# A change to a kernel

A Trainium2 kernel in Tile for eight cores. Each change is traced through the code before it is run; then its result is given, and at the end why.

## The inputs

From the reference program:

~~~python
D_MODEL = 2048
BATCH = 1
SEQ = 512
DEPTH = 1
CHUNK = 64
N_META = 16
D_RWKV = 1024
RWKV_HEAD = 64
N_RWKV_HEADS = D_RWKV // RWKV_HEAD
D_DECAY_LORA = 64
D_AAA_LORA = 64
D_CONV = 1024
CONV_GROUP = 64
CONV_WIDTH = 3
RMS_EPS = 1e-6
LNX_EPS = 64e-5
RW_COLS = 4 * D_RWKV + D_DECAY_LORA + D_AAA_LORA
CV_COLS = 4 * D_CONV
IN_COLS = RW_COLS + CV_COLS
D_MIX = D_RWKV + D_CONV
kernel_name = "hymba_rwkv7_shortconv_block"
_drawn_inputs = setup_float32
def setup_float32(seed: int = 0) -> dict:
    key = jax.random.key(0)
    ks = jax.random.split(key, 20)
    f32 = jnp.float32
    x = jax.random.normal(ks[0], (BATCH, SEQ, D_MODEL), f32)
    meta_tokens = jax.random.normal(ks[1], (N_META, D_MODEL), f32)
    norm_in_g = 1.0 + 0.05 * jax.random.normal(ks[2], (DEPTH, D_MODEL), f32)
    w_in = jax.random.normal(ks[3], (DEPTH, D_MODEL, IN_COLS), f32) * D_MODEL ** -0.5
    mu_shift = jax.random.uniform(ks[4], (DEPTH, RW_COLS), f32)
    w0 = jax.random.uniform(ks[5], (DEPTH, D_RWKV), f32, minval=-6.0, maxval=1.0)
    w_lora_up = jax.random.normal(ks[6], (DEPTH, D_DECAY_LORA, D_RWKV), f32) * D_DECAY_LORA ** -0.5
    a0 = 0.1 * jax.random.normal(ks[7], (DEPTH, D_RWKV), f32)
    a_lora_up = jax.random.normal(ks[8], (DEPTH, D_AAA_LORA, D_RWKV), f32) * D_AAA_LORA ** -0.5
    k_k = 0.85 + 0.05 * jax.random.normal(ks[9], (DEPTH, D_RWKV), f32)
    k_a = 1.0 + 0.05 * jax.random.normal(ks[10], (DEPTH, D_RWKV), f32)
    r_k = 0.1 * jax.random.normal(ks[11], (DEPTH, N_RWKV_HEADS, RWKV_HEAD), f32)
    lnx_g = 1.0 + 0.05 * jax.random.normal(ks[12], (DEPTH, D_RWKV), f32)
    lnx_b = 0.01 * jax.random.normal(ks[13], (DEPTH, D_RWKV), f32)
    conv_w = jax.random.normal(ks[14], (DEPTH, CONV_WIDTH, D_CONV), f32) * CONV_WIDTH ** -0.5
    w_out = jax.random.normal(ks[15], (DEPTH, D_MIX, D_MODEL), f32) * D_MIX ** -0.5
    norm_f_g = 1.0 + 0.05 * jax.random.normal(ks[16], (D_MODEL,), f32)
    return {"x": x, "meta_tokens": meta_tokens, "norm_in_g": norm_in_g, "w_in": w_in,
            "mu_shift": mu_shift, "w0": w0, "w_lora_up": w_lora_up, "a0": a0,
            "a_lora_up": a_lora_up, "k_k": k_k, "k_a": k_a, "r_k": r_k,
            "lnx_g": lnx_g, "lnx_b": lnx_b, "conv_w": conv_w, "w_out": w_out,
            "norm_f_g": norm_f_g}
def setup_float32(seed=0):
    import zlib
    import numpy as np
    out = dict(_drawn_inputs(seed))
    spreads = {}
    factors = {'w_lora_up': 3.754,
     'a0': 5.063,
     'k_k': 12.272,
     'k_a': 3.761,
     'lnx_g': 3.981,
     'lnx_b': 28.445}
    for name, (base, spread) in spreads.items():
        noise = np.random.default_rng([zlib.crc32(name.encode()), seed]).standard_normal(out[name].shape)
        drawn = base * np.exp(spread * noise) if base else spread * noise
        out[name] = __import__('jax').numpy.asarray(drawn.astype(out[name].dtype))
    for name, factor in factors.items():
        out[name] = (out[name] * factor).astype(out[name].dtype)
    return out
def setup_inputs():
    return {k: jnp.asarray(v).astype(jnp.bfloat16) for k, v in setup_float32(0).items()}
~~~

## The kernel

This version passes the check below.

~~~python
import numpy as np
import ml_dtypes
from concourse import mybir
import concourse.bass as bass
from concourse.libnrt import PhysicalAddress, get_dma_mask_from_physical
SH = ("core_a", "core_b", "hbm")
GROUPS = [list(range(8))]
BF = mybir.dt.bfloat16
F32 = mybir.dt.float32
AF = mybir.ActivationFunctionType
ALU = mybir.AluOpType
L, NM, D = 528, 16, 2048
HL = 264
def input_shard_spec():
    return {
        "w0": (None, SH), "a0": (None, SH), "k_k": (None, SH), "k_a": (None, SH),
        "r_k": (None, SH, None), "lnx_g": (None, SH), "lnx_b": (None, SH),
        "conv_w": (None, None, SH), "w_lora_up": (None, None, SH), "a_lora_up": (None, None, SH),
        "w_out": (None, None, SH), "norm_f_g": (SH,),
    }
def _consts():
    c = {}
    i64 = np.zeros((128, 64)); cen = np.zeros((128, 64)); mn = np.zeros((128, 128)); mb = np.zeros((128, 64)); mi = np.zeros((128, 64))
    t = np.arange(64)
    for h in range(2):
        for s in range(64):
            p = 64 * h + s
            i64[p, s] = 1
            cen[p, :] = -1.0 / 64
            cen[p, s] += 1
            mn[p, :64] = -1.0 * (t < s); mn[p, 64:] = -1.0 * (s < t)
            mb[p] = s < t
            mi[p] = s <= t
    c["i64"] = i64; c["cen"] = cen; c["mn"] = mn; c["mb"] = mb; c["mi"] = mi
    bo = np.zeros((128, 128)); bo[:64, :64] = 1; bo[64:, 64:] = 1
    c["bones"] = bo; c["bmean"] = bo / 64
    off, cur = {}, 0
    for k, v in c.items():
        off[k] = (cur, v.shape[1]); cur += v.shape[1]
    return np.concatenate(list(c.values()), 1), off
def _select():
    s = np.zeros((8, 82, 66 + 32))
    for r in range(8):
        for t in range(66):
            s[r, t if (r or t >= 16) else 66 + t, t] = 1
        s[r, :32, 66:] = np.eye(32)
    return s.reshape(8 * 82, 98)
def _peer(arm, r):
    node_base = arm.logical - arm.logical % 8
    for q in range(8):
        pa = PhysicalAddress.from_phys(arm.pa.host_device_id * 8 + q, node_id=arm.node_id_4)
        if pa.to_logical() == node_base + r:
            return pa
def kernel(tc, ins, outs):
    nc = tc.nc
    V, S, P, T = nc.vector, nc.scalar, nc.gpsimd, nc.tensor
    pid = nc.partition_id()
    out = outs[0]
    x, meta, w_in = ins["x"][0], ins["meta_tokens"], ins["w_in"][0]
    cst, off = _consts()
    cdram = nc.inline_tensor(cst.astype(ml_dtypes.bfloat16), name="cst_tab")
    sdram = nc.inline_tensor(_select().astype(ml_dtypes.bfloat16), name="sel_tab")
    from contextlib import ExitStack
    with ExitStack() as es:
        sb = es.enter_context(tc.sbuf_pool(name="sb", bufs=1))
        wk = es.enter_context(tc.sbuf_pool(name="wk", bufs=2))
        pp = es.enter_context(tc.psum_pool(name="pp", bufs=2))
        pr = es.enter_context(tc.psum_pool(name="pr", bufs=1))
        def tl(name, shape, dt=BF):
            return sb.tile(shape, dt, name=name)
        def pslot(name, shape, dt=F32):
            return pp.tile(shape, dt, name=name, tag="pp")
        xm = tl("xm", [82, D])
        sel = tl("sel", [82, 98])
        prg = tl("prg", [16, 128])
        prow = tl("prow", [16, 128])
        ct = tl("ct", [128, cst.shape[1]])
        C = {k: ct[:, o:o + n] for k, (o, n) in off.items()}
        dma = nc.sync.dma_start
        dma(out=xm[16:66, :], in_=x[bass.ds(pid * 66, 50), :])
        before = nc.s_assert_within(pid * 66 - ((pid + 7) >> 3) * 16, 0, 446, skip_runtime_bounds_check_because="66 r - 16 for r in 1..7, 0 for r = 0")
        dma(out=xm[0:16, :], in_=x[bass.ds(before, 16), :])
        dma(out=xm[66:82, :], in_=meta[:, :])
        dma(out=sel[:], in_=sdram[bass.ds(pid * 82, 82), :])
        dma(out=prg[:], in_=ins["norm_in_g"][0].rearrange("(k c) -> k c", c=128))
        wv = w_in.rearrange("(k p) c -> p k c", p=128)
        order = ["lo", "k", "v", "r", "g", "hc", "Cg", "gc", "Bg"]
        colbase = {"r": 0, "k": 1024, "v": 2048, "g": 3072, "Bg": 4224, "Cg": 5248, "hc": 6272, "gc": 7296}
        wt = {}
        def loadw(j):
            wt[j] = wk.tile([128, 16, 128], BF, name=f"w_{j}", tag="w", bufs=5)
            dma(out=wt[j][:], in_=wv[:, :, 4096:4224] if j == "lo" else wv[:, :, bass.ds(pid * 128 + colbase[j], 128)])
        loadw("lo")
        dma(out=ct[:], in_=cdram[:, :])
        V.memset(prow[:], 0.0)
        dma(out=prow[4:5, :], in_=ins["mu_shift"][:, 4096:4224])
        for j, nm in enumerate(["w0", "a0"]):
            dma(out=prow[5 + j:6 + j, :], in_=ins[nm][:, :])
        lup = tl("lup", [128, 128])
        dma(out=lup[0:64, :], in_=ins["w_lora_up"][0])
        loadw("k")
        dma(out=lup[64:128, :], in_=ins["a_lora_up"][0])
        dma(out=prow[0:4, :], in_=ins["mu_shift"][0, 0:4096].rearrange("(j c) -> j c", j=4)[:, bass.ds(pid * 128, 128)])
        for j, nm in enumerate(["k_k", "k_a"]):
            dma(out=prow[7 + j:8 + j, :], in_=ins[nm][:, :])
        dma(out=prow[9:10, :], in_=ins["r_k"][:].rearrange("a h n -> a (h n)"))
        dma(out=prow[10:11, :], in_=ins["lnx_g"][:, :])
        loadw("v")
        dma(out=prow[11:12, :], in_=ins["lnx_b"][:, :])
        dma(out=prow[12:15, :], in_=ins["conv_w"][0])
        for j in order[3:]:
            loadw(j)
        wo = tl("wo", [128, 16, 256])
        dma(out=wo[:], in_=ins["w_out"][0].rearrange("(k p) c -> p k c", p=128))
        xres = tl("xres", [128, 4, 256])
        dma(out=xres[:], in_=x.rearrange("(i p) c -> p i c", p=128)[:, :, bass.ds(pid * 256, 256)])
        gf = tl("gf", [128, 256])
        dma(out=gf[:], in_=ins["norm_f_g"][:].unsqueeze(0).to_broadcast([128, 256]))
        mine = tl("mine", [128, 16, 66])
        agh = [tl(f"agh{j}", [128, 8, 4, 66]) for j in range(4)]
        zsb = tl("zsb", [128, 66]); agz = tl("agz", [128, 8, 66])
        mix, ag = {}, {}
        MK = [("c", 0), ("c", 1), ("r", 0), ("r", 1)]
        for b, hf in MK:
            mix[b, hf] = tl(f"mix{b}{hf}", [128, 256])
            ag[b, hf] = tl(f"ag{b}{hf}", [128, 8, 256])
        gb = tl("gb", [128, 4, 8, 258], mybir.dt.uint16)
        gbB, gbF = gb[:].bitcast(BF), gb[:].bitcast(F32)
        cc = es.enter_context(tc.collective(replica_groups=GROUPS, sems=13,
                                            shared_outs=[t[:] for t in agh] + [agz[:]] + [ag[k][:] for k in MK] + [gb[:]]))
        sem = dict(zip(["h0", "h1", "h2", "h3", "z"] + MK + [0, 1, 2, 3], cc.sems))
        def gather(key, dst, src):
            inc = cc.remote_dma_broadcast_einops(dst, src, remote_sem=sem[key], repeat="R p f -> S p R f")
            cc.wait_inc(sem[key], inc, acquire=[dst])
        epsb = tl("epsb", [128, 3], F32)
        V.memset(epsb[:, 0:1], 1e-6)
        V.memset(epsb[:, 1:2], 64e-5)
        V.memset(epsb[:, 2:3], 12.0 * float(np.log(2.0)))
        eps_in, eps_ln, b_kk = epsb[:, 0:1], epsb[:, 1:2], epsb[:, 2:3]
        dum = tl("dum", [128, 1], F32)
        S.activation(dum[:], epsb[:, 0:1], AF.Ln)
        smask = tl("smask", [128, L])
        P.memset(smask[:], 1.0)
        P.memset(smask[:, 0:1], 0.0)
        P.memset(smask[:, 16:L:64], 0.0)
        P.memset(gbF, 0.0)
        ss = tl("ss", [82, 2], F32)
        junk = tl("junk", [128, 2, 1024])
        S.activation(junk[0:82, 0], xm[:, 0:1024], AF.Square, accum_out=ss[:, 0:1])
        V.scalar_tensor_tensor(junk[0:82, 1], in0=xm[:, 1024:2048], scalar=1.0, in1=xm[:, 1024:2048], op0=ALU.mult, op1=ALU.mult, accum_out=ss[:, 1:2])
        sbias = tl("sbias", [82, 1], F32)
        V.tensor_scalar(sbias[:], ss[:, 1:2], 1.0 / D, 1e-6, op0=ALU.mult, op1=ALU.add)
        rs = tl("rs", [82, 1], F32)
        S.activation(rs[:], ss[:, 0:1], AF.Ln, scale=1.0 / D, bias=sbias[:])
        S.activation(rs[:], rs[:], AF.Exp, scale=-0.5)
        dh = tl("dh", [82, 66]); dl = tl("dl", [82, 66])
        V.tensor_scalar(dh[:], sel[:, 0:66], rs[:], None, op0=ALU.mult)
        V.scalar_tensor_tensor(dl[:], in0=sel[:, 0:66], scalar=rs[:], in1=dh[:], op0=ALU.mult, op1=ALU.subtract)
        psg = pslot("psg", [128, 16], BF)
        T.transpose(psg[:], prg[:], sel[0:16, 66:82])
        gin = tl("gin", [128, 16], F32)
        V.tensor_copy(gin[:], psg[:])
        for j in range(4):
            pt = pr.tile([128, 4, 66], F32, name="xp", tag=["a1", "b1", "a2", "b2"][j])
            for kk in range(4):
                k = 4 * j + kk
                T.matmul(pt[:, kk], lhsT=xm[:, 128 * k:128 * k + 128], rhs=dh[:], start=True, stop=False)
                T.matmul(pt[:, kk], lhsT=xm[:, 128 * k:128 * k + 128], rhs=dl[:], start=False, stop=True)
            if j != 1:
                V.tensor_tensor(mine[:, 4 * j:4 * j + 4], in0=pt[:], in1=gin[:, 4 * j:4 * j + 4].unsqueeze(2).to_broadcast([128, 4, 66]), op=ALU.mult)
            else:
                for kk in range(4):
                    S.activation(mine[:, 4 * j + kk], pt[:, kk], AF.Copy, scale=gin[:, 4 * j + kk:4 * j + kk + 1])
            gather(f"h{j}", agh[j][:].rearrange("p r k t -> p r (k t)"), mine[:, 4 * j:4 * j + 4].rearrange("p k t -> p (k t)"))
        pz = pslot("pz", [128, 66])
        for k in range(16):
            T.matmul(pz[:], lhsT=wt["lo"][:, k, :], rhs=mine[:, k], start=k == 0, stop=k == 15)
        S.activation(zsb[:], pz[:], AF.Copy)
        gather("z", agz[:], zsb[:])
        agzf = agz[:].rearrange("p r t -> p (r t)")
        prm = tl("prm", [128, 16], F32)
        pst = pslot("pst", [128, 16], BF)
        T.transpose(pst[:], prow[:], sel[0:16, 66:82])
        V.tensor_copy(prm[:], pst[:])
        col = lambda j: prm[:, j:j + 1]
        mu1 = tl("mu1", [128, 5], F32)
        V.tensor_scalar(mu1[:], prm[:, 0:5], -1.0, 1.0, op0=ALU.mult, op1=ALU.add)
        hw = tl("hw", [128, 4], F32)
        V.tensor_scalar(hw[:], prm[:, 5:9], 0.5, None, op0=ALU.mult)
        ka1 = tl("ka1", [128, 1], F32)
        V.tensor_scalar(ka1[:], prm[:, 8:9], -0.5, 1.0, op0=ALU.mult, op1=ALU.add)
        cwh = tl("cwh", [128, 3], F32)
        V.tensor_scalar(cwh[:], prm[:, 12:15], 0.5, None, op0=ALU.mult)
        h2 = lambda ap: ap.rearrange("p (a b) -> p a b", a=2)
        def proj(j):
            ps = pslot("psp", [128, 2, 512])
            for k in range(16):
                for a in range(2):
                    T.matmul(ps[:, a, 0:HL].rearrange("p (r t) -> p r t", r=4), lhsT=wt[j][:, k, :], rhs=agh[k // 4][:, 4 * a:4 * a + 4, k % 4, :],
                             start=k == 0, stop=k == 15)
            return ps[:, :, 0:HL]
        def shift(j, src, mi):
            t1 = wk.tile([128, L + 2], BF, name="t1")
            V.memset(t1[:, 0:1], 0.0)
            S.activation(h2(t1[:, 1:L + 1]), src, AF.Copy, scale=col(mi))
            o = tl(f"p_{j}", [128, L])
            V.scalar_tensor_tensor(h2(o[:]), in0=src, scalar=mu1[:, mi:mi + 1], in1=h2(t1[:, 0:L]), op0=ALU.mult, op1=ALU.add)
            return o
        lo = shift("lo", h2(agzf), 4)
        tw = tl("tw", [64, L])
        S.activation(tw[:], lo[0:64, :], AF.Tanh)
        def up(rows, src):
            ps = pslot("psp", [128, 2, 512])
            for a in range(2):
                T.matmul(ps[:, a, 0:HL], lhsT=lup[rows, :], rhs=src[:, a * HL:(a + 1) * HL], start=True, stop=True)
            return ps[:, :, 0:HL]
        zw = up(slice(0, 64), tw[:])
        th = tl("th", [128, L], F32)
        S.activation(h2(th[:]), zw, AF.Tanh, scale=0.5, bias=hw[:, 0:1])
        za = up(slice(64, 128), lo[64:128, :])
        tha = tl("tha", [128, L])
        S.activation(h2(tha[:]), za, AF.Tanh, scale=0.5, bias=hw[:, 1:2])
        c5 = float(0.5 * np.exp(-0.5))
        lw = tl("lw", [128, L], F32)
        V.tensor_scalar(lw[:], th[:], -c5, -c5, op0=ALU.mult, op1=ALU.add)
        cum = tl("cum", [128, L], F32)
        V.tensor_tensor_scan(cum[:], smask[:], lw[:], 0.0, op0=ALU.mult, op1=ALU.add)
        Pb = tl("Pb", [128, L + 2])
        V.memset(Pb[:, 0:1], 1.0)
        S.activation(Pb[:, 1:L + 1], cum[:], AF.Exp)
        Pn = tl("Pn", [128, L])
        S.activation(Pn[:], cum[:], AF.Exp, scale=-1.0)
        PC = tl("PC", [128, 9], F32)
        S.activation(PC[:], cum[:, 15:L:64], AF.Exp)
        kPe = tl("kPe", [128, L])
        V.tensor_scalar(kPe[:], Pb[:, 0:L], col(7), None, op0=ALU.mult)
        V.tensor_copy(kPe[:, 16:L:64], col(7).to_broadcast([128, 8]))
        aa = tl("aa", [128, L]); fk = tl("fk", [128, L]); kaP = tl("kaP", [128, L]); fkP = tl("fkP", [128, L])
        V.tensor_scalar(aa[:], tha[:], 0.5, 0.5, op0=ALU.mult, op1=ALU.add)
        V.scalar_tensor_tensor(kaP[:], in0=aa[:], scalar=col(7), in1=Pn[:], op0=ALU.mult, op1=ALU.mult)
        V.tensor_scalar(fk[:], tha[:], hw[:, 3:4], ka1[:], op0=ALU.mult, op1=ALU.add)
        V.tensor_tensor(fkP[:], in0=fk[:], in1=Pn[:], op=ALU.mult)
        kt = shift("k", proj("k"), 1)
        sq = tl("sq", [128, L])
        S.activation(sq[:], kt[:], AF.Square, scale=col(7))
        n2 = pslot("n2", [128, 2, 512])
        for a in range(2):
            T.matmul(n2[:, a, 0:HL], lhsT=C["bones"], rhs=sq[:, a * HL:(a + 1) * HL], start=True, stop=True)
        n2s = tl("n2s", [128, L], F32)
        V.tensor_scalar(h2(n2s[:]), n2[:, :, 0:HL], 1e-24, None, op0=ALU.max)
        S.activation(n2s[:], n2s[:], AF.Ln, scale=float(2.0 ** 24))
        ri = tl("ri", [128, L])
        S.activation(ri[:], n2s[:], AF.Exp, scale=-0.5, bias=b_kk)
        kr = tl("kr", [128, L])
        V.tensor_tensor(kr[:], in0=kt[:], in1=ri[:], op=ALU.mult)
        al = tl("al", [128, L]); be = tl("be", [128, L]); ka = tl("ka", [128, L])
        V.tensor_tensor(al[:], in0=kr[:], in1=kPe[:], op=ALU.mult)
        V.tensor_tensor(be[:], in0=kr[:], in1=kaP[:], op=ALU.mult)
        V.tensor_tensor(ka[:], in0=kt[:], in1=fkP[:], op=ALU.mult)
        hs = lambda h, n: slice(64 * h, 64 * h + n)
        class Grp:
            def __init__(g, gi, t0, n, c, tags):
                g.gi, g.t0, g.n, g.c, g.tags = gi, t0, n, c, tags
                g.ci = {0: 0, 1: 1, 2: 5}[gi]
                g.steps = 3 if gi == 2 else n
                g.rows = [hs(0, c), hs(1, c)] if c < 64 else [slice(0, 128)]
            def t(g, q):
                return slice(g.t0 + q * g.c, g.t0 + (q + 1) * g.c)
            def ps(g, nm, shape, w):
                return pr.tile(shape, F32, name=nm, tag=g.tags[w])
            def sbt(g, nm, shape, bufs=1):
                return wk.tile(shape, BF, name=f"{nm}_{g.gi}", bufs=bufs)
            def each(g, fn):
                for q in range(g.n):
                    for h in range(2):
                        fn(q, hs(h, g.c), hs(h, 64))
            def inverse(g):
                n, c = g.n, g.c
                pN = g.ps("pN", [128, 2, n, c], 0)
                def f(q, o, ch):
                    T.matmul(pN[o, 0, q], lhsT=al[ch, g.t(q)], rhs=be[ch, g.t(q)], start=True, stop=True)
                    T.matmul(pN[o, 1, q], lhsT=be[ch, g.t(q)], rhs=al[ch, g.t(q)], start=True, stop=True)
                g.each(f)
                PQ = g.sbt("PQ", [128, 2, n, c], 2)
                mn = C["mn"].rearrange("p (a b) -> p a b", a=2)
                for rw in g.rows:
                    m = rw.stop - rw.start
                    V.tensor_tensor(PQ[rw], in0=pN[rw], in1=mn[rw, :, 0:c].unsqueeze(2).to_broadcast([m, 2, n, c]), op=ALU.mult)
                yield
                pB = g.ps("pB", [128, n, c], 1)
                g.each(lambda q, o, ch: T.matmul(pB[o, q], lhsT=ka[ch, g.t(q)], rhs=al[ch, g.t(q)], start=True, stop=True))
                g.B3 = g.sbt("B3", [128, n, c])
                R = g.sbt("R", [128, n, c], 2)
                for rw in g.rows:
                    m = rw.stop - rw.start
                    V.tensor_tensor(R[rw], in0=PQ[rw, 1], in1=C["i64"][rw, 0:c].unsqueeze(1).to_broadcast([m, n, c]), op=ALU.add)
                    V.tensor_tensor(g.B3[rw], in0=pB[rw], in1=C["mb"][rw, 0:c].unsqueeze(1).to_broadcast([m, n, c]), op=ALU.mult)
                g.tr = g.sbt("tr", [128, 4, n, 64])
                p4 = pslot("p4", [128, 3, n, 64] if n == 4 else [128, 3, n, 64])
                for w, src in enumerate([al, be, ka]):
                    g.each(lambda q, o, ch: T.matmul(p4[o, w, q], lhsT=src[ch, g.t(q)], rhs=C["i64"][ch, :], start=True, stop=True))
                for rw in g.rows:
                    S.activation(g.tr[rw, 0:3], p4[rw], AF.Copy)
                yield
                m_ = 2
                while m_ < c:
                    kk = 2 if 2 * m_ < c else 1
                    pn = g.ps("pn", [128, 2, n, c], 0)
                    def f(q, o, ch):
                        T.matmul(pn[o, 0, q], lhsT=PQ[o, 1, q], rhs=PQ[o, 0, q], start=True, stop=True)
                        if kk == 2:
                            T.matmul(pn[o, 1, q], lhsT=PQ[o, 0, q], rhs=PQ[o, 1, q], start=True, stop=True)
                    g.each(f)
                    PQ = g.sbt("PQ", [128, 2, n, c], 2)
                    for rw in g.rows:
                        S.activation(PQ[rw, 0:kk], pn[rw, 0:kk], AF.Copy)
                    pR = g.ps("pR", [128, n, c], 1)
                    g.each(lambda q, o, ch: T.matmul(pR[o, q], lhsT=PQ[o, 0, q], rhs=R[o, q], start=True, stop=True))
                    Rn = g.sbt("R", [128, n, c], 2)
                    for rw in g.rows:
                        V.tensor_tensor(Rn[rw], in0=pR[rw], in1=R[rw], op=ALU.add)
                    R = Rn
                    m_ *= 2
                    yield
                g.R = R
            def values(g):
                n, c = g.n, g.c
                pv = pslot("pv", [128, 2, 512])
                tv = pv[:, 0, 0:n * 64].rearrange("p (a b) -> p a b", a=n)
                lv = pv[:, 1, 0:n * 64].rearrange("p (a b) -> p a b", a=n)
                g.each(lambda q, o, ch: T.matmul(tv[o, q], lhsT=v_[ch, g.t(q)], rhs=C["cen"][ch, :], start=True, stop=True))
                for rw in g.rows:
                    S.activation(g.tr[rw, 3], tv[rw], AF.Copy)
                LV = g.sbt("LV", [128, n, 64])
                g.each(lambda q, o, ch: T.matmul(lv[o, q], lhsT=g.B3[o, q], rhs=g.tr[o, 3, q], start=True, stop=True))
                for rw in g.rows:
                    S.activation(LV[rw], lv[rw], AF.Copy)
                yield
                pw = g.ps("pw", [128, 2, n, 64], 0)
                def f(q, o, ch):
                    T.matmul(pw[o, 0, q], lhsT=g.R[o, q], rhs=g.tr[o, 0, q], start=True, stop=True)
                    T.matmul(pw[o, 1, q], lhsT=g.R[o, q], rhs=LV[o, q], start=True, stop=True)
                g.each(f)
                g.WU = g.sbt("WU", [128, 2, n, 64])
                for rw in g.rows:
                    V.tensor_scalar(g.WU[rw, 0], pw[rw, 0], -1.0, None, op0=ALU.mult)
                    S.activation(g.WU[rw, 1], pw[rw, 1], AF.Copy, scale=-1.0)
                yield
                if g.gi:
                    pg = g.ps("pg", [128, n, 64], 1)
                    g.each(lambda q, o, ch: T.matmul(pg[ch, q], lhsT=g.WU[o, 0, q], rhs=g.tr[o, 1, q], start=True, stop=True))
                    g.GT = g.sbt("GT", [128, n, 64])
                    V.tensor_tensor(g.GT[:], in0=pg[:], in1=C["i64"].unsqueeze(1).to_broadcast([128, n, 64]), op=ALU.add)
                g.pS = g.ps("pS", [128, n, 64], 0)
                def f(q, o, ch):
                    if q == g.steps:
                        return
                    T.matmul(g.pS[ch, q], lhsT=g.tr[o, 2, q], rhs=g.tr[o, 3, q], start=True, stop=False)
                    T.matmul(g.pS[ch, q], lhsT=g.tr[o, 1, q], rhs=g.WU[o, 1, q], start=False, stop=True)
                g.each(f)
                g.Dp = wk.tile([128, n, 64], F32, name=f"Dp_{g.gi}", bufs=1)
                V.tensor_tensor(g.Dp[:, 0:g.steps], in0=g.pS[:, 0:g.steps], in1=PC[:, g.ci:g.ci + g.steps].unsqueeze(2).to_broadcast([128, g.steps, 64]), op=ALU.mult)
                yield
            def chain(g, Sp, ci):
                g.S = [Sp]
                for q in range(g.steps):
                    Sn = tl(f"S{ci + q}", [128, 64])
                    if Sp is None:
                        V.tensor_copy(Sn[:], g.Dp[:, q])
                    else:
                        pc = g.ps("pc", [128, 64], 0)
                        for h in range(2):
                            ch = hs(h, 64)
                            T.matmul(pc[ch], lhsT=g.GT[ch, q], rhs=Sp[ch], start=True, stop=True)
                        V.scalar_tensor_tensor(Sn[:], in0=pc[:], scalar=PC[:, ci + q:ci + q + 1], in1=g.Dp[:, q], op0=ALU.mult, op1=ALU.add)
                    Sp = Sn
                    g.S.append(Sp)
                return Sp
            def outputs(g):
                n, c = g.n, g.c
                pX = g.ps("pX", [128, 2, n, c], 1)
                def f(q, o, ch):
                    T.matmul(pX[o, 0, q], lhsT=ka[ch, g.t(q)], rhs=rho[ch, g.t(q)], start=True, stop=True)
                    T.matmul(pX[o, 1, q], lhsT=be[ch, g.t(q)], rhs=rho[ch, g.t(q)], start=True, stop=True)
                g.each(f)
                X = g.sbt("X", [128, 2, n, c])
                V.tensor_tensor(X[:], in0=pX[:], in1=C["mi"].unsqueeze(1).unsqueeze(1).to_broadcast([128, 2, n, c]), op=ALU.mult)
                yield
                pq = g.ps("pq", [128, n, c], 1)
                def f(q, o, ch):
                    T.matmul(pq[ch, q], lhsT=g.WU[o, 0, q], rhs=X[o, 1, q], start=True, stop=True)
                g.each(f)
                Q = g.sbt("Q", [128, n, c])
                V.tensor_tensor(Q[:], in0=pq[:], in1=rho[:, g.t0:g.t0 + n * c].rearrange("p (a b) -> p a b", a=n), op=ALU.add)
                yield
                g.py = g.ps("py", [128, n, c], 1)
                def f(q, o, ch):
                    T.matmul(g.py[ch, q], lhsT=g.tr[o, 3, q], rhs=X[o, 0, q], start=q == 0, stop=False)
                    T.matmul(g.py[ch, q], lhsT=g.WU[o, 1, q], rhs=X[o, 1, q], start=False, stop=False)
                    T.matmul(g.py[ch, q], lhsT=g.S[q][ch], rhs=Q[ch, q], start=False, stop=q == n - 1)
                g.each(f)
                yield
        def lockstep(*gens):
            gens = list(gens)
            while gens:
                gens = [g for g in gens if next(g, 0) != 0]
        g0 = Grp(0, 0, 1, 16, ("a2", "b2")); g1 = Grp(1, 16, 4, 64, ("a1", "b1")); g2 = Grp(2, 272, 4, 64, ("a2", "b2"))
        lockstep(g0.inverse(), g1.inverse(), g2.inverse())
        v_ = shift("v", proj("v"), 2)
        lockstep(g0.values(), g1.values(), g2.values())
        S0 = g0.chain(None, 0)
        S1 = g1.chain(S0, 1)
        g2.chain(S1, 5)
        r_ = shift("r", proj("r"), 0)
        rho = tl("rho", [128, L])
        V.tensor_tensor(rho[:], in0=r_[:], in1=Pb[:, 1:L + 1], op=ALU.mult)
        kp = tl("kp", [128, L]); rk1 = tl("rk1", [128, 512])
        P.tensor_tensor(kp[:], in0=kt[:], in1=fk[:], op=ALU.mult)
        lockstep(g1.outputs(), g2.outputs())
        ysq = tl("ysq", [128, 512]); ysb = tl("ysb", [128, 512])
        for hf, g in enumerate((g1, g2)):
            sl = slice(256 * hf, 256 * hf + 256)
            S.activation(ysq[:, sl], g.py[:].rearrange("p a b -> p (a b)"), AF.Square)
            V.tensor_copy(ysb[:, sl], g.py[:].rearrange("p a b -> p (a b)"))
        V.scalar_tensor_tensor(rk1[:], in0=r_[:, 16:L], scalar=col(9), in1=kp[:, 16:L], op0=ALU.mult, op1=ALU.mult)
        pbn = pslot("pbn", [128, 512])
        T.matmul(pbn[:], lhsT=C["bones"], rhs=rk1[:], start=True, stop=True)
        bon = tl("bon", [128, 512])
        V.tensor_tensor(bon[:], in0=pbn[:], in1=v_[:, 16:L], op=ALU.mult)
        g_ = shift("g", proj("g"), 3)
        tg = tl("tg", [128, 512]); sg = tl("sg", [128, 512])
        S.activation(tg[:], g_[:, 16:L], AF.Tanh, scale=0.5)
        V.tensor_scalar(tg[:], tg[:], 0.5, 0.5, op0=ALU.mult, op1=ALU.add)
        V.tensor_tensor(sg[:], in0=tg[:], in1=g_[:, 16:L], op=ALU.mult)
        psc = proj("gc")
        tgc = tl("tgc", [128, L]); sgc = tl("sgc", [128, L])
        S.activation(h2(tgc[:]), psc, AF.Tanh, scale=0.5)
        V.scalar_tensor_tensor(h2(sgc[:]), in0=h2(tgc[:]), scalar=1.0, in1=psc, op0=ALU.add, op1=ALU.mult)
        hc = tl("hc", [128, L])
        S.activation(h2(hc[:]), proj("hc"), AF.Copy)
        u = tl("u", [128, L])
        V.tensor_tensor(h2(u[:]), in0=h2(hc[:]), in1=proj("Cg"), op=ALU.mult)
        c1 = tl("c1", [128, 512]); c2 = tl("c2", [128, L])
        V.tensor_scalar(c1[:], u[:, 16:L], cwh[:, 2:3], None, op0=ALU.mult)
        V.scalar_tensor_tensor(c1[:], in0=u[:, 15:L - 1], scalar=cwh[:, 1:2], in1=c1[:], op0=ALU.mult, op1=ALU.add)
        V.scalar_tensor_tensor(c1[:], in0=u[:, 14:L - 2], scalar=cwh[:, 0:1], in1=c1[:], op0=ALU.mult, op1=ALU.add)
        V.tensor_tensor(c2[:, 16:L], in0=c1[:], in1=sgc[:, 16:L], op=ALU.mult)
        for hf in range(2):
            sl = slice(256 * hf, 256 * hf + 256)
            pv = pslot("pv", [128, 256])
            T.matmul(pv[:], lhsT=C["bmean"], rhs=ysq[:, sl], start=True, stop=True)
            rst = wk.tile([128, 256], F32, name="rst"); rsb = wk.tile([128, 256], BF, name="rsb")
            S.activation(rst[:], pv[:], AF.Ln, bias=eps_ln)
            S.activation(rsb[:], rst[:], AF.Exp, scale=-0.5)
            yn = wk.tile([128, 256], BF, name="yn")
            V.tensor_tensor(yn[:], in0=ysb[:, sl], in1=rsb[:], op=ALU.mult)
            V.scalar_tensor_tensor(yn[:], in0=yn[:], scalar=col(10), in1=bon[:, sl], op0=ALU.mult, op1=ALU.add)
            V.scalar_tensor_tensor(mix["r", hf][:], in0=yn[:], scalar=col(11), in1=sg[:, sl], op0=ALU.add, op1=ALU.mult)
            gather(("r", hf), ag["r", hf][:], mix["r", hf][:])
        pbg = proj("Bg")
        V.tensor_tensor(mix["c", 0][:, 0:248], in0=c2[:, 16:264], in1=pbg[:, 0, 16:264], op=ALU.mult)
        V.tensor_tensor(mix["c", 0][:, 248:256], in0=c2[:, 264:272], in1=pbg[:, 1, 0:8], op=ALU.mult)
        gather(("c", 0), ag["c", 0][:], mix["c", 0][:])
        V.tensor_tensor(mix["c", 1][:], in0=c2[:, 272:528], in1=pbg[:, 1, 8:264], op=ALU.mult)
        gather(("c", 1), ag["c", 1][:], mix["c", 1][:])
        po = [pr.tile([128, 256], F32, name=f"po{i}", tag=["a1", "b1", "a2", "b2"][i]) for i in range(4)]
        for b in ("r", "c"):
            for hf in range(2):
                for r in range(8):
                    for i2 in range(2):
                        T.matmul(po[2 * hf + i2][:], lhsT=ag[b, hf][:, r, 128 * i2:128 * i2 + 128], rhs=wo[:, r + (8 if b == "c" else 0), :],
                                 start=(b, r) == ("r", 0), stop=(b, r) == ("c", 7))
        for i in range(4):
            hh = wk.tile([128, 256], F32, name="hh")
            V.tensor_tensor(hh[:], in0=po[i][:], in1=xres[:, i, :], op=ALU.add)
            S.activation(junk[:, 0, 0:256], hh[:], AF.Square, accum_out=gbF[:, i, 0, 128:129])
            V.tensor_tensor(gbB[:, i, 0, 0:256], in0=hh[:], in1=gf[:], op=ALU.mult)
            for arm in tc.SwitchCoreId([mybir.EngineType.Pool], n=128):
                me = arm.logical % 8
                dst = _peer(arm, 0)
                if me:
                    cc.remote_dma(gb[:, i, me, :], gb[:, i, 0, :], remote_sem=sem[i], pid=dst.pnc, routing_id=dst.rid,
                                  dma_engine_mask=get_dma_mask_from_physical(arm.pa.phys, dst.phys))
                else:
                    tot = sum(bin(get_dma_mask_from_physical(_peer(arm, r).phys, dst.phys)).count("1") for r in range(1, 8))
                    cc.wait_entry_barrier(synchronizes=[gb[:]])
                    cc.wait_inc(sem[i], tot, acquire=[gb[:, i]])
        for i in range(4):
            s8 = wk.tile([128, 1], F32, name="s8")
            V.reduce_sum(s8[:], gbF[:, i, :, 128], axis=mybir.AxisListType.X)
            S.activation(s8[:], s8[:], AF.Ln, scale=1.0 / D, bias=eps_in)
            S.activation(s8[:], s8[:], AF.Exp, scale=-0.5)
            ot = wk.tile([128, 8, 256], BF, name="ot")
            V.tensor_scalar(ot[:], gbB[:, i, :, 0:256], s8[:], None, op0=ALU.mult)
            nc.sync.dma_start(out=out[0, 128 * i:128 * i + 128, :], in_=ot[:].rearrange("p a b -> p (a b)"))
~~~

## The check

Each version is built for the chip and then run in the instruction-level simulator with its race detector on. The run must end, and the outputs must be finite and agree with the reference within bounds. A version can fail by a data race, a semaphore race, a deadlock, NaN or inf, wrong values, a read of memory that it has not written, or a refusal by the build. The simulator fills memory that was never written with NaN and refuses most reads of bytes that still belong to an earlier tile. Tile gives a tile its slot at its first write; tiles of one tag take their slots in the order in which the code first writes them, while other ready work may be reordered; a deadlock over slots is found when the kernel is built.

## Change 1, to the kernel above

~~~diff
--- before.py
+++ after.py
@@ -70,6 +70,18 @@
             return sb.tile(shape, dt, name=name)
         def pslot(name, shape, dt=F32):
             return pp.tile(shape, dt, name=name, tag="pp")
+        def pbank(name, shape, tag, dt=F32):
+            return pr.tile(shape, dt, name=name, tag=tag)
+        def after(late, *early):
+            for e in early:
+                tc.add_manual_dep(late.ins, e.ins.name, mybir.DependencyInfo(mybir.DependencyClass.NoSync, mybir.DependencyReason.DATA), reason="order")
+        LNEXP, EXPTANH = "natural_log_exp_and_others", "exp_and_others"
+        S.preload_act_table_set(LNEXP)
+        warm = tl("warm", [128, 256])
+        V.memset(warm[:], 1.0)
+        pwm = pslot("pwm", [128, 2, 512])
+        for i in range(16):
+            T.matmul(pwm[:, i % 2, 0:256], lhsT=warm[:, 0:128], rhs=warm[:], start=True, stop=True)
         xm = tl("xm", [82, D])
         sel = tl("sel", [82, 98])
         prg = tl("prg", [16, 128])
@@ -77,48 +89,51 @@
         ct = tl("ct", [128, cst.shape[1]])
         C = {k: ct[:, o:o + n] for k, (o, n) in off.items()}
         dma = nc.sync.dma_start
+        wv = w_in.rearrange("(k p) c -> p k c", p=128)
+        colbase = {"r": 0, "k": 1024, "v": 2048, "g": 3072, "Bg": 4224, "Cg": 5248, "hc": 6272, "gc": 7296}
+        wt = {}
+        mine = tl("mine", [128, 16, 66]); zsb = tl("zsb", [128, 66])
+        def loadw(j, gate=None):
+            wt[j] = wk.tile([128, 16, 128], BF, name=f"w_{j}", tag="w", bufs=5)
+            if gate is not None:
+                V.tensor_copy(wt[j][0:1, 0, 0:1], gate)
+            dma(out=wt[j][:], in_=wv[:, :, 4096:4224] if j == "lo" else wv[:, :, bass.ds(pid * 128 + colbase[j], 128)])
+        dma(out=xm[66:82, :], in_=meta[:, :])
+        dma(out=prg[:], in_=ins["norm_in_g"][0].rearrange("(k c) -> k c", c=128))
         dma(out=xm[16:66, :], in_=x[bass.ds(pid * 66, 50), :])
         before = nc.s_assert_within(pid * 66 - ((pid + 7) >> 3) * 16, 0, 446, skip_runtime_bounds_check_because="66 r - 16 for r in 1..7, 0 for r = 0")
         dma(out=xm[0:16, :], in_=x[bass.ds(before, 16), :])
-        dma(out=xm[66:82, :], in_=meta[:, :])
         dma(out=sel[:], in_=sdram[bass.ds(pid * 82, 82), :])
-        dma(out=prg[:], in_=ins["norm_in_g"][0].rearrange("(k c) -> k c", c=128))
-        wv = w_in.rearrange("(k p) c -> p k c", p=128)
-        order = ["lo", "k", "v", "r", "g", "hc", "Cg", "gc", "Bg"]
-        colbase = {"r": 0, "k": 1024, "v": 2048, "g": 3072, "Bg": 4224, "Cg": 5248, "hc": 6272, "gc": 7296}
-        wt = {}
-        def loadw(j):
-            wt[j] = wk.tile([128, 16, 128], BF, name=f"w_{j}", tag="w", bufs=5)
-            dma(out=wt[j][:], in_=wv[:, :, 4096:4224] if j == "lo" else wv[:, :, bass.ds(pid * 128 + colbase[j], 128)])
-        loadw("lo")
+        loadw("k")
         dma(out=ct[:], in_=cdram[:, :])
+        lup = tl("lup", [128, 128])
+        dma(out=lup[0:64, :], in_=ins["w_lora_up"][0])
+        dma(out=lup[64:128, :], in_=ins["a_lora_up"][0])
         V.memset(prow[:], 0.0)
         dma(out=prow[4:5, :], in_=ins["mu_shift"][:, 4096:4224])
-        for j, nm in enumerate(["w0", "a0"]):
+        for j, nm in enumerate(["w0", "a0", "k_k", "k_a"]):
             dma(out=prow[5 + j:6 + j, :], in_=ins[nm][:, :])
-        lup = tl("lup", [128, 128])
-        dma(out=lup[0:64, :], in_=ins["w_lora_up"][0])
-        loadw("k")
-        dma(out=lup[64:128, :], in_=ins["a_lora_up"][0])
         dma(out=prow[0:4, :], in_=ins["mu_shift"][0, 0:4096].rearrange("(j c) -> j c", j=4)[:, bass.ds(pid * 128, 128)])
-        for j, nm in enumerate(["k_k", "k_a"]):
-            dma(out=prow[7 + j:8 + j, :], in_=ins[nm][:, :])
         dma(out=prow[9:10, :], in_=ins["r_k"][:].rearrange("a h n -> a (h n)"))
         dma(out=prow[10:11, :], in_=ins["lnx_g"][:, :])
-        loadw("v")
         dma(out=prow[11:12, :], in_=ins["lnx_b"][:, :])
         dma(out=prow[12:15, :], in_=ins["conv_w"][0])
-        for j in order[3:]:
-            loadw(j)
+        def late_loads():
+            loadw("v", mine[0:1, 15, 0:1])
+            loadw("lo")
+            loadw("r")
+        def later_loads():
+            loadw("g", zsb[0:1, 0:1])
+            for j in ["gc", "hc", "Cg", "Bg"]:
+                loadw(j)
+            dma(out=wo[:], in_=ins["w_out"][0].rearrange("(k p) c -> p k c", p=128))
+            dma(out=xres[:], in_=x.rearrange("(i p) c -> p i c", p=128)[:, :, bass.ds(pid * 256, 256)])
+            dma(out=gf[:], in_=ins["norm_f_g"][:].unsqueeze(0).to_broadcast([128, 256]))
         wo = tl("wo", [128, 16, 256])
-        dma(out=wo[:], in_=ins["w_out"][0].rearrange("(k p) c -> p k c", p=128))
         xres = tl("xres", [128, 4, 256])
-        dma(out=xres[:], in_=x.rearrange("(i p) c -> p i c", p=128)[:, :, bass.ds(pid * 256, 256)])
         gf = tl("gf", [128, 256])
-        dma(out=gf[:], in_=ins["norm_f_g"][:].unsqueeze(0).to_broadcast([128, 256]))
-        mine = tl("mine", [128, 16, 66])
         agh = [tl(f"agh{j}", [128, 8, 4, 66]) for j in range(4)]
-        zsb = tl("zsb", [128, 66]); agz = tl("agz", [128, 8, 66])
+        agz = tl("agz", [128, 8, 66])
         mix, ag = {}, {}
         MK = [("c", 0), ("c", 1), ("r", 0), ("r", 1)]
         for b, hf in MK:
@@ -137,13 +152,10 @@
         V.memset(epsb[:, 1:2], 64e-5)
         V.memset(epsb[:, 2:3], 12.0 * float(np.log(2.0)))
         eps_in, eps_ln, b_kk = epsb[:, 0:1], epsb[:, 1:2], epsb[:, 2:3]
-        dum = tl("dum", [128, 1], F32)
-        S.activation(dum[:], epsb[:, 0:1], AF.Ln)
         smask = tl("smask", [128, L])
         P.memset(smask[:], 1.0)
         P.memset(smask[:, 0:1], 0.0)
         P.memset(smask[:, 16:L:64], 0.0)
-        P.memset(gbF, 0.0)
         ss = tl("ss", [82, 2], F32)
         junk = tl("junk", [128, 2, 1024])
         S.activation(junk[0:82, 0], xm[:, 0:1024], AF.Square, accum_out=ss[:, 0:1])
@@ -156,7 +168,7 @@
         dh = tl("dh", [82, 66]); dl = tl("dl", [82, 66])
         V.tensor_scalar(dh[:], sel[:, 0:66], rs[:], None, op0=ALU.mult)
         V.scalar_tensor_tensor(dl[:], in0=sel[:, 0:66], scalar=rs[:], in1=dh[:], op0=ALU.mult, op1=ALU.subtract)
-        psg = pslot("psg", [128, 16], BF)
+        psg = pbank("psg", [128, 16], "b2", BF)
         T.transpose(psg[:], prg[:], sel[0:16, 66:82])
         gin = tl("gin", [128, 16], F32)
         V.tensor_copy(gin[:], psg[:])
@@ -172,14 +184,9 @@
                 for kk in range(4):
                     S.activation(mine[:, 4 * j + kk], pt[:, kk], AF.Copy, scale=gin[:, 4 * j + kk:4 * j + kk + 1])
             gather(f"h{j}", agh[j][:].rearrange("p r k t -> p r (k t)"), mine[:, 4 * j:4 * j + 4].rearrange("p k t -> p (k t)"))
-        pz = pslot("pz", [128, 66])
-        for k in range(16):
-            T.matmul(pz[:], lhsT=wt["lo"][:, k, :], rhs=mine[:, k], start=k == 0, stop=k == 15)
-        S.activation(zsb[:], pz[:], AF.Copy)
-        gather("z", agz[:], zsb[:])
-        agzf = agz[:].rearrange("p r t -> p (r t)")
+        late_loads()
         prm = tl("prm", [128, 16], F32)
-        pst = pslot("pst", [128, 16], BF)
+        pst = pbank("pst", [128, 16], "a1", BF)
         T.transpose(pst[:], prow[:], sel[0:16, 66:82])
         V.tensor_copy(prm[:], pst[:])
         col = lambda j: prm[:, j:j + 1]
@@ -206,20 +213,39 @@
             o = tl(f"p_{j}", [128, L])
             V.scalar_tensor_tensor(h2(o[:]), in0=src, scalar=mu1[:, mi:mi + 1], in1=h2(t1[:, 0:L]), op0=ALU.mult, op1=ALU.add)
             return o
+        kt = shift("k", proj("k"), 1)
+        sq = tl("sq", [128, L])
+        S.activation(sq[:], kt[:], AF.Square, scale=col(7))
+        n2s = tl("n2s", [128, L], F32)
+        for a in range(2):
+            sl = slice(a * HL, (a + 1) * HL)
+            n2 = pbank("n2", [128, HL], ("a1", "b1")[a])
+            T.matmul(n2[:], lhsT=C["bones"], rhs=sq[:, sl], start=True, stop=True)
+            V.tensor_scalar(n2s[:, sl], n2[:], 1e-24, None, op0=ALU.max)
+        S.activation(n2s[:], n2s[:], AF.Ln, scale=float(2.0 ** 24))
+        ri = tl("ri", [128, L])
+        ri_i = S.activation(ri[:], n2s[:], AF.Exp, scale=-0.5, bias=b_kk)
+        after(S.preload_act_table_set(EXPTANH), ri_i)
+        kr = tl("kr", [128, L])
+        V.tensor_tensor(kr[:], in0=kt[:], in1=ri[:], op=ALU.mult)
+        pz = pbank("pz", [128, 66], "a1")
+        for k in range(16):
+            T.matmul(pz[:], lhsT=wt["lo"][:, k, :], rhs=mine[:, k], start=k == 0, stop=k == 15)
+        S.activation(zsb[:], pz[:], AF.Copy)
+        later_loads()
+        gather("z", agz[:], zsb[:])
+        agzf = agz[:].rearrange("p r t -> p (r t)")
         lo = shift("lo", h2(agzf), 4)
         tw = tl("tw", [64, L])
         S.activation(tw[:], lo[0:64, :], AF.Tanh)
-        def up(rows, src):
-            ps = pslot("psp", [128, 2, 512])
+        th = tl("th", [128, L], F32)
+        tha = tl("tha", [128, L])
+        for rows, src, dst, bi, tags in ((slice(0, 64), tw[:], th, 0, ("a2", "b2")), (slice(64, 128), lo[64:128, :], tha, 1, ("a1", "b1"))):
             for a in range(2):
-                T.matmul(ps[:, a, 0:HL], lhsT=lup[rows, :], rhs=src[:, a * HL:(a + 1) * HL], start=True, stop=True)
-            return ps[:, :, 0:HL]
-        zw = up(slice(0, 64), tw[:])
-        th = tl("th", [128, L], F32)
-        S.activation(h2(th[:]), zw, AF.Tanh, scale=0.5, bias=hw[:, 0:1])
-        za = up(slice(64, 128), lo[64:128, :])
-        tha = tl("tha", [128, L])
-        S.activation(h2(tha[:]), za, AF.Tanh, scale=0.5, bias=hw[:, 1:2])
+                sl = slice(a * HL, (a + 1) * HL)
+                ps = pbank("pup", [128, HL], tags[a])
+                T.matmul(ps[:], lhsT=lup[rows, :], rhs=src[:, sl], start=True, stop=True)
+                S.activation(dst[:, sl], ps[:], AF.Tanh, scale=0.5, bias=hw[:, bi:bi + 1])
         c5 = float(0.5 * np.exp(-0.5))
         lw = tl("lw", [128, L], F32)
         V.tensor_scalar(lw[:], th[:], -c5, -c5, op0=ALU.mult, op1=ALU.add)
@@ -240,19 +266,6 @@
         V.scalar_tensor_tensor(kaP[:], in0=aa[:], scalar=col(7), in1=Pn[:], op0=ALU.mult, op1=ALU.mult)
         V.tensor_scalar(fk[:], tha[:], hw[:, 3:4], ka1[:], op0=ALU.mult, op1=ALU.add)
         V.tensor_tensor(fkP[:], in0=fk[:], in1=Pn[:], op=ALU.mult)
-        kt = shift("k", proj("k"), 1)
-        sq = tl("sq", [128, L])
-        S.activation(sq[:], kt[:], AF.Square, scale=col(7))
-        n2 = pslot("n2", [128, 2, 512])
-        for a in range(2):
-            T.matmul(n2[:, a, 0:HL], lhsT=C["bones"], rhs=sq[:, a * HL:(a + 1) * HL], start=True, stop=True)
-        n2s = tl("n2s", [128, L], F32)
-        V.tensor_scalar(h2(n2s[:]), n2[:, :, 0:HL], 1e-24, None, op0=ALU.max)
-        S.activation(n2s[:], n2s[:], AF.Ln, scale=float(2.0 ** 24))
-        ri = tl("ri", [128, L])
-        S.activation(ri[:], n2s[:], AF.Exp, scale=-0.5, bias=b_kk)
-        kr = tl("kr", [128, L])
-        V.tensor_tensor(kr[:], in0=kt[:], in1=ri[:], op=ALU.mult)
         al = tl("al", [128, L]); be = tl("be", [128, L]); ka = tl("ka", [128, L])
         V.tensor_tensor(al[:], in0=kr[:], in1=kPe[:], op=ALU.mult)
         V.tensor_tensor(be[:], in0=kr[:], in1=kaP[:], op=ALU.mult)
@@ -287,20 +300,26 @@
                     m = rw.stop - rw.start
                     V.tensor_tensor(PQ[rw], in0=pN[rw], in1=mn[rw, :, 0:c].unsqueeze(2).to_broadcast([m, 2, n, c]), op=ALU.mult)
                 yield
-                pB = g.ps("pB", [128, n, c], 1)
-                g.each(lambda q, o, ch: T.matmul(pB[o, q], lhsT=ka[ch, g.t(q)], rhs=al[ch, g.t(q)], start=True, stop=True))
+                pB = g.ps("pB", [128, 512], 1)
+                pb_ = pB[:, 0:n * c].rearrange("p (a b) -> p a b", a=n); pk = pB[:, 256:256 + n * 64].rearrange("p (a b) -> p a b", a=n)
+                def f(q, o, ch):
+                    T.matmul(pb_[o, q], lhsT=ka[ch, g.t(q)], rhs=al[ch, g.t(q)], start=True, stop=True)
+                    T.matmul(pk[o, q], lhsT=ka[ch, g.t(q)], rhs=C["i64"][ch, :], start=True, stop=True)
+                g.each(f)
                 g.B3 = g.sbt("B3", [128, n, c])
                 R = g.sbt("R", [128, n, c], 2)
+                g.tr = g.sbt("tr", [128, 4, n, 64])
                 for rw in g.rows:
                     m = rw.stop - rw.start
                     V.tensor_tensor(R[rw], in0=PQ[rw, 1], in1=C["i64"][rw, 0:c].unsqueeze(1).to_broadcast([m, n, c]), op=ALU.add)
-                    V.tensor_tensor(g.B3[rw], in0=pB[rw], in1=C["mb"][rw, 0:c].unsqueeze(1).to_broadcast([m, n, c]), op=ALU.mult)
-                g.tr = g.sbt("tr", [128, 4, n, 64])
-                p4 = pslot("p4", [128, 3, n, 64] if n == 4 else [128, 3, n, 64])
-                for w, src in enumerate([al, be, ka]):
+                    V.tensor_tensor(g.B3[rw], in0=pb_[rw], in1=C["mb"][rw, 0:c].unsqueeze(1).to_broadcast([m, n, c]), op=ALU.mult)
+                    S.activation(g.tr[rw, 2], pk[rw], AF.Copy)
+                yield
+                p4 = g.ps("p4", [128, 2, n, 64], 1)
+                for w, src in enumerate([al, be]):
                     g.each(lambda q, o, ch: T.matmul(p4[o, w, q], lhsT=src[ch, g.t(q)], rhs=C["i64"][ch, :], start=True, stop=True))
                 for rw in g.rows:
-                    S.activation(g.tr[rw, 0:3], p4[rw], AF.Copy)
+                    S.activation(g.tr[rw, 0:2], p4[rw], AF.Copy)
                 yield
                 m_ = 2
                 while m_ < c:
@@ -325,9 +344,9 @@
                 g.R = R
             def values(g):
                 n, c = g.n, g.c
-                pv = pslot("pv", [128, 2, 512])
-                tv = pv[:, 0, 0:n * 64].rearrange("p (a b) -> p a b", a=n)
-                lv = pv[:, 1, 0:n * 64].rearrange("p (a b) -> p a b", a=n)
+                pv = g.ps("pv", [128, 512], 1)
+                tv = pv[:, 0:n * 64].rearrange("p (a b) -> p a b", a=n)
+                lv = pv[:, 256:256 + n * 64].rearrange("p (a b) -> p a b", a=n)
                 g.each(lambda q, o, ch: T.matmul(tv[o, q], lhsT=v_[ch, g.t(q)], rhs=C["cen"][ch, :], start=True, stop=True))
                 for rw in g.rows:
                     S.activation(g.tr[rw, 3], tv[rw], AF.Copy)
@@ -405,8 +424,8 @@
             while gens:
                 gens = [g for g in gens if next(g, 0) != 0]
         g0 = Grp(0, 0, 1, 16, ("a2", "b2")); g1 = Grp(1, 16, 4, 64, ("a1", "b1")); g2 = Grp(2, 272, 4, 64, ("a2", "b2"))
+        v_ = shift("v", proj("v"), 2)
         lockstep(g0.inverse(), g1.inverse(), g2.inverse())
-        v_ = shift("v", proj("v"), 2)
         lockstep(g0.values(), g1.values(), g2.values())
         S0 = g0.chain(None, 0)
         S1 = g1.chain(S0, 1)
@@ -423,18 +442,18 @@
             S.activation(ysq[:, sl], g.py[:].rearrange("p a b -> p (a b)"), AF.Square)
             V.tensor_copy(ysb[:, sl], g.py[:].rearrange("p a b -> p (a b)"))
         V.scalar_tensor_tensor(rk1[:], in0=r_[:, 16:L], scalar=col(9), in1=kp[:, 16:L], op0=ALU.mult, op1=ALU.mult)
-        pbn = pslot("pbn", [128, 512])
+        pbn = pbank("pbn", [128, 512], "a1")
         T.matmul(pbn[:], lhsT=C["bones"], rhs=rk1[:], start=True, stop=True)
         bon = tl("bon", [128, 512])
         V.tensor_tensor(bon[:], in0=pbn[:], in1=v_[:, 16:L], op=ALU.mult)
         g_ = shift("g", proj("g"), 3)
         tg = tl("tg", [128, 512]); sg = tl("sg", [128, 512])
-        S.activation(tg[:], g_[:, 16:L], AF.Tanh, scale=0.5)
+        tg_i = S.activation(tg[:], g_[:, 16:L], AF.Tanh, scale=0.5)
         V.tensor_scalar(tg[:], tg[:], 0.5, 0.5, op0=ALU.mult, op1=ALU.add)
         V.tensor_tensor(sg[:], in0=tg[:], in1=g_[:, 16:L], op=ALU.mult)
         psc = proj("gc")
         tgc = tl("tgc", [128, L]); sgc = tl("sgc", [128, L])
-        S.activation(h2(tgc[:]), psc, AF.Tanh, scale=0.5)
+        tgc_i = S.activation(h2(tgc[:]), psc, AF.Tanh, scale=0.5)
         V.scalar_tensor_tensor(h2(sgc[:]), in0=h2(tgc[:]), scalar=1.0, in1=psc, op0=ALU.add, op1=ALU.mult)
         hc = tl("hc", [128, L])
         S.activation(h2(hc[:]), proj("hc"), AF.Copy)
@@ -445,12 +464,15 @@
         V.scalar_tensor_tensor(c1[:], in0=u[:, 15:L - 1], scalar=cwh[:, 1:2], in1=c1[:], op0=ALU.mult, op1=ALU.add)
         V.scalar_tensor_tensor(c1[:], in0=u[:, 14:L - 2], scalar=cwh[:, 0:1], in1=c1[:], op0=ALU.mult, op1=ALU.add)
         V.tensor_tensor(c2[:, 16:L], in0=c1[:], in1=sgc[:, 16:L], op=ALU.mult)
+        P.memset(gbF, 0.0)
+        pre3 = S.preload_act_table_set(LNEXP)
+        after(pre3, tgc_i, tg_i)
         for hf in range(2):
             sl = slice(256 * hf, 256 * hf + 256)
-            pv = pslot("pv", [128, 256])
+            pv = pbank("pv", [128, 256], ("a1", "a2")[hf])
             T.matmul(pv[:], lhsT=C["bmean"], rhs=ysq[:, sl], start=True, stop=True)
             rst = wk.tile([128, 256], F32, name="rst"); rsb = wk.tile([128, 256], BF, name="rsb")
-            S.activation(rst[:], pv[:], AF.Ln, bias=eps_ln)
+            after(S.activation(rst[:], pv[:], AF.Ln, bias=eps_ln), pre3)
             S.activation(rsb[:], rst[:], AF.Exp, scale=-0.5)
             yn = wk.tile([128, 256], BF, name="yn")
             V.tensor_tensor(yn[:], in0=ysb[:, sl], in1=rsb[:], op=ALU.mult)
~~~

### Trace

Step 1, the hunks in order.
- Top: `pbank` (pool `pr`) and `after` (NoSync edges); ACT table preload; `warm` [128,256] bf16; 16 matmuls into `pwm`, tag "pp".
- Loads: `xm`, `prg`, `sel` reordered. `w` tag order becomes k, v, lo, r, g, gc, hc, Cg, Bg over 5 slots. v is gated by a copy from `mine`, g by a copy from `zsb`. `wo`, `xres`, `gf` load after Bg.
- `dum` removed; `P.memset(gbF, 0.0)` moved behind the convolution.
- `psg` to "b2", `pst` to "a1".
- The k projection, norm and `kr` move before `pz`; `n2` is split over a1/b1, `pz` goes to a1, `pup` to a2/b2 then a1/b1.
- `inverse`: `pB` holds two halves; `p4` has 2 planes in tag 1. `values`: `pv` is one bank.
- `v_` moves before `inverse`. `pbn` to a1; last `pv` to a1/a2; `pre3` edges.

Step 2, PSUM space. "pp" is at most [128,2,512] F32, 2 banks × 2 bufs = 4. The four `pr` tags take one bank each if no tile exceeds 2048 B. `pB` and `pv` are 512×4 = 2048; `p4` is 2×4×64×4 = 2048; `n2` and `pup` are 264×4 = 1056. The total is 8 banks.

Step 3, warm-up. `V.memset(warm[:], 1.0)` writes all that both operands read. Each output is [128,256] F32, 1024 B inside one bank, with `start=True`. Nothing reads `pwm`, so no value depends on it, and its slot is released after the last matmul.

Step 4, weight slots. First writes: k, v, lo, r, g fill five slots. Could gc wait on something behind it? It is sixth and needs one release; `proj("k")` is traced before `later_loads()` and depends on gathers and on its own weight load, which is first. hc needs a second: lo's readers are the `pz` matmuls, also earlier. Cg waits for `proj("v")`, whose weight DMA precedes it on the sync queue. Bg waits for `proj("r")`, whose load also precedes. `wo`, `xres`, `gf` stand behind Bg, and their readers come at the end. Consumption k, lo, v, r, g, gc, hc, Cg, Bg never needs a load queued behind its own release.

Step 5, gates. `V.tensor_copy(wt[j][0:1, 0, 0:1], gate)` is a bf16 [1,1] copy. `mine[0:1,15]` is written at j=3, before `late_loads()`; `zsb` is written by `S.activation(zsb[:], pz[:], AF.Copy)` before `later_loads()`. The DMA then overwrites that byte pair, a WAW on one tile that Tile tracks, so the final weight is exact. `wo`, `xres`, `gf` are bound before the closure is called.

Step 6, parameter rows. The loop covers `w0,a0,k_k,k_a` at rows 5..8, the rows of the removed loops. Row 15 stays zero from the memset. `prm`, `mu1`, `hw` precede `shift("k")`, and `b_kk` is set earlier. `xm` receives 0:16, 16:66 and 66:82, all 82 rows.

Step 7, single-buffer tags before `inverse`. b2: `psg` is read into `gin`, then xp j=3. a1: xp0, `pst` (read by `prm`), n2(0), `pz`, `pup`. Each reader is traced before the next tile's first write. `n2` a=0 covers columns 0:264 and a=1 covers 264:528, so `n2s` is complete before Ln. `pup` for rows 0:64 uses a2/b2 and for rows 64:128 uses a1/b1. Different row tiles writing one bank would collide by the Trainium skill's PSUM page, but these banks differ.

Step 8, merged `pB`. For n=4, c=64: `pb_` is columns 0:256, `pk` 256:512. For g0, c=16: `pb_` is 0:16, `pk` 256:320. Does the second `start=True` spoil the first result? The PSUM page says that it clears bits over the bank and not data, and both groups are single matmuls. h=0 uses rows 0:64 and outputs from partition 0; h=1 uses rows 64:128 and outputs from partition 64: separate quadrants. V reads `pb_` while S reads `pk` of the same bank. Would that collide? They are one tensor, and Tile serializes any same-bank pair of two engines within a tensor.

Step 9, `p4` and `tr`. Plane 2 is written by `S.activation(g.tr[rw, 2], pk[rw], AF.Copy)`, planes 0:2 from `p4`, plane 3 in `values`. All four exist before `pw`, `pg` and `pS` read them. For g0 only 0:16 and 64:80 are written, and readers index `[o, ...]` with those ranges.

Step 10, `values` in one bank. `tv` at 0:256 is copied out before `lv` at 256:512 is written. The `lv` matmuls need `tr` plane 3. For g0 the second row's copy reads partitions 64:80 while the h=0 `lv` writes partition 0: another quadrant, and serialized by bank too.

Step 11, g0 and g2 share a2/b2. Step trips: g0 `pN`, g1 `pN`, g2 `pN`; then `pB` thrice; then `p4` thrice; in the middle `pn`/`pR`; last, `pS` feeding `Dp`. Every tile is fully read before its generator yields, so no tile is still live when the other group's next one is first written.

Step 12, the tail. `pbn` in a1 follows `pc`. `py` in b1/b2 is read before it. `pv` takes a1, a2. `po` takes all four in first-write order 0,1,2,3. The NoSync edges run tanh → `pre3` → Ln; both tanhs depend on g and gc, never on `pv`. There is no cycle.

Step 13, tables. `EXPTANH` follows the `ri` Exp, so the n2 Ln is before it. Later Exp and Tanh share that set by the ScalarE page, and Ln comes after `pre3`. The page adds that the back end puts a load before an activation that needs one.

Step 14, the moved memset. Non-zero cores read slots 1..7 of `gb` in `V.reduce_sum` and the scaling; the memset still writes them first. On every core V and S write `gb[:, i, 0]` after it in the trace. Could a peer's write reach core 0's slot before core 0's memset? A peer sends only after `po`, which needs `ag` from core 0 for r and c. Those broadcasts are traced behind the memset, and the memset has no input to wait for. The old memset also stood after the collective was opened. But nothing local ties memset completion to a broadcast by data: `mix` does not read `gb`. The GPSIMD page says that program order is no barrier between Q7 cores. The internals of `cc` and its ready signals are not printed, so this ordering stays open.

Step 15, weighing. Slots, banks, values and first writes all close. The riskiest access is the late `P.memset(gbF, 0.0)` against peers' writes; if it failed, it would be as a data race. A slot deadlock is the next risk, and Step 4 finds none. The forecast is that the version passes.

Verdict before the run: it passes the check (chance of passing: 75 in 100).

### Result

The version passed the check.

## Why change 1 passed

A near version read memory that it had not written, or went out of bounds:

~~~text
concourse.bass_interp.WorkerFailure: Worker process crashed during simulation: 1 (exit code 1), 2 (exit code 1), 3 (exit code 1), 4 (exit code 1), 5 (exit code 1), 6 (exit code 1), 7 (exit code 1), 8 (exit code 1)
Worker 1 raised RuntimeError: Attempt to read data for sbuf tensor zsb_139 (id: 13) accessed memory that's uninitialized
(The other workers' errors are in this exception's `raised`, and on stderr.)
~~~

From that version to this one:

~~~diff
--- before.py
+++ after.py
@@ -123,4 +123,5 @@
             loadw("lo")
             loadw("r")
+        def later_loads():
             loadw("g", zsb[0:1, 0:1])
             for j in ["gc", "hc", "Cg", "Bg"]:
@@ -232,4 +233,5 @@
             T.matmul(pz[:], lhsT=wt["lo"][:, k, :], rhs=mine[:, k], start=k == 0, stop=k == 15)
         S.activation(zsb[:], pz[:], AF.Copy)
+        later_loads()
         gather("z", agz[:], zsb[:])
         agzf = agz[:].rearrange("p r t -> p (r t)")
~~~

The place most easily broken is the gate `V.tensor_copy(wt[j][0:1, 0, 0:1], gate)` with `gate = zsb[0:1, 0:1]`. Tile makes a read wait for a write only if that write stands before it in the code. Here `S.activation(zsb[:], pz[:], AF.Copy)` comes first and `later_loads()` follows, so the copy into `w_g` waits for a written `zsb`. The other gate, `mine[0:1, 15, 0:1]`, is safe already inside `late_loads()`, because the `j` loop has by then written `mine[:, 12:16]`.

In the near version, `loadw("g", zsb[0:1, 0:1])` belonged to `late_loads()`, which is called right after that loop, before `pz` is computed. The copy then had no earlier writer to wait for, and the only relation left was that the later activation must not overwrite what it reads. Worker 1 stopped with "sbuf tensor zsb_139 (id: 13) accessed memory that's uninitialized", and all eight workers crashed. The message names the buffer but not the instruction; the gate copy is the only read of `zsb` ahead of its write.

The rule that decides it, that memory must be written before it is read, comes from the check's description and the message; that code order sets the dependence is how Tile tracks reads and writes of a tile. The two hunks make `later_loads` a separate function and call it after the activation.

The trace in hindsight. The forecast was right. Step 5 decided it: it placed the `zsb` write "before `later_loads()`", and the same step checked `mine` at j=3. One step is false. Step 11 says "Every tile is fully read before its generator yields", but `g.py` is read only after `outputs` has ended; it is harmless, since g1 holds b1, g2 holds b2, and g0 runs no `outputs`. Step 14 rested on unprinted collective internals and left the late `P.memset(gbF, 0.0)` open; the pass shows that the detector reported nothing there, but settles nothing about the chip. The slot order of Step 4 is settled, as the build found no deadlock.

To carry over. When a load is gated by a small copy from a buffer, check that the buffer's write stands in the code before the call that issues the copy, not merely before the place where the helper's result is used.
